# Recurrent-convolutional mixer, layer norm and top-4 SwiGLU mixture of experts

A Trainium2 kernel in raw Bass, and a series of changes to it. Each change is traced through the code, then its result is given.

The kernel projects the input into five pieces, runs a gated linear recurrence and a short convolution, multiplies by `w_out` into PSUM banks 0 to 3, and normalises the result into `xs`. A router then picks four experts per token, and the vector engine derives per-expert block counts, which it stores as running ends in `bounds`. The expert phase walks blocks of 32 slots: the tensor engine gathers rows, applies gate-up and down weights that the sync engine streams into `gu_buf` and `dn_buf`, and adds the results back into banks 0 to 3. Within each block the scalar and vector engines empty banks `HB`, `Y0`, `Y1` and `TB`, and a last normalisation writes the output. All order between engines comes from explicit semaphores, and in the expert phase most of them count one increment per block.

## The inputs

The reference program's inputs, by name, type and shape:

~~~text
x: float32 [1, 256, 1024]
w_in: float32 [1, 1024, 2560]
conv_w: float32 [1, 3, 512]
lru_conv_w: float32 [1, 4, 512]
lru_conv_b: float32 [1, 512]
w_rgate: float32 [1, 8, 64, 64]
b_rgate: float32 [1, 512]
w_igate: float32 [1, 8, 64, 64]
b_igate: float32 [1, 512]
lru_lambda: float32 [1, 512]
w_out: float32 [1, 1024, 1024]
ln1_g: float32 [1, 1024]
ln1_b: float32 [1, 1024]
w_router: float32 [1, 1024, 32]
b_router: float32 [1, 32]
w_gate_up: float32 [1, 32, 1024, 2048]
b_gate_up: float32 [1, 32, 2048]
w_down: float32 [1, 32, 1024, 1024]
b_down: float32 [1, 32, 1024]
ln2_g: float32 [1, 1024]
ln2_b: float32 [1, 1024]
~~~

## The kernel

This version passes the check below.

~~~python
from contextlib import ExitStack
import concourse.bass as bass
from concourse import mybir
F32 = mybir.dt.float32
BF16 = mybir.dt.bfloat16
I32 = mybir.dt.int32
U32 = mybir.dt.uint32
ALU = mybir.AluOpType
ACT = mybir.ActivationFunctionType
AX = mybir.AxisListType
P = 128
SLOTS = 32
GROUPS = P // SLOTS
LRU_C = 8.0
SWIGLU_LIMIT = 7.0
SWIGLU_ALPHA = 1.702
LN_EPS = 1e-5
TOP_K = 4
GELU_IN = 2.0 * (2.0 / 3.141592653589793) ** 0.5
GELU_CUBE = 0.044715
TINY = 1e-35
def trunk(nc, x, w_in, conv_w, lru_conv_w, lru_conv_b, w_rgate, b_rgate, w_igate, b_igate, lru_lambda, w_out,
          ln1_g, ln1_b, w_router, b_router, w_gate_up, b_gate_up, w_down, b_down, ln2_g, ln2_b, out):
    SEQ, D = x.shape[1], x.shape[2]
    KT = D // P
    TH = SEQ // P
    C = D // 2
    CT = C // P
    E = w_router.shape[2]
    F = w_down.shape[2]
    HD = w_rgate.shape[2]
    CW = conv_w.shape[1]
    LW = lru_conv_w.shape[1]
    alpha = (2.0 * x.shape[0]) ** 0.25
    assert (SEQ, D, E, F) == (256, 1024, 32, 1024) and 2 * HD == P
    QF = F // GROUPS
    MAXB = TOP_K * SEQ // SLOTS + E
    GC = 4
    DC = 2
    GK = KT // GC
    PIECE = 512
    RX, RG, CC, CH, CB = range(5)
    COLS = {RX: 3 * C, RG: 3 * C + C, CC: C, CH: 2 * C, CB: 0}
    with ExitStack() as ctx:
        def sb(name, shape, dt=F32):
            return ctx.enter_context(nc.sbuf_tensor(name, shape, dt))
        def sem(name):
            return ctx.enter_context(nc.semaphore(name))
        gu_buf = sb("gu_buf", [P, 2, KT, 2 * F])
        dn_buf = sb("dn_buf", [P, DC, GROUPS, D])
        xs = sb("xs", [P, TH, D])
        turned = sb("turned", [P, KT, SEQ])
        mix = sb("mix", [P, KT, SEQ])
        late = sb("late", [P, 2, D])
        wr = sb("wr", [P, KT, E])
        ident = sb("ident", [P, P])
        stack_ident = sb("stack_ident", [P, E])
        slot_iota = sb("slot_iota", [P, GROUPS, SLOTS])
        before = sb("before", [P, P], BF16)
        ones_bf = sb("ones_bf", [P, P], BF16)
        block_base = sb("block_base", [P, MAXB + 1])
        part_iota = sb("part_iota", [P, 1])
        b_rout = sb("b_rout", [P, E])
        onehot = sb("onehot", [P, TH, GROUPS, SLOTS])
        gated = sb("gated", [P, TH, P])
        back = sb("back", [P, TH * P])
        rows = sb("rows", [P, QF])
        rows_t = sb("rows_t", [P, 2, P])
        glu = sb("glu", [P, QF])
        lin = sb("lin", [P, QF])
        sig = sb("sig", [P, QF])
        act_t = sb("act_t", [P, 2, P])
        bias_sel = sb("bias_sel", [P, SLOTS])
        places = sb("places", [P, TH, E])
        gates = sb("gates", [P, TH, E])
        small = sb("small", [P, 384])
        bounds = sb("bounds", [1, E + 1], I32)
        expert_of = sb("expert_of", [1, P], I32)
        gates_t = sb("gates_t", [E, TH * P])
        w_piece = gu_buf[:, 1].rearrange("p (s a) (b n) -> p s (a b) n", s=4, n=PIECE)
        piece_slot = {RX: 0, RG: 1, CC: 2, CH: 3, CB: 0}
        w_out_v = gu_buf[:, 1, 2:6].rearrange("p a (b n) -> p (a b) n", n=D)
        scratch = dn_buf[:].rearrange("p m j n -> p (m j n)")
        at = [0]
        def take(n):
            at[0] += n
            return scratch[:, at[0] - n:at[0]]
        rx = take(CT * (SEQ + LW - 1)).rearrange("p (i t) -> p i t", i=CT)
        cv = take(CT * (SEQ + CW - 1)).rearrange("p (i t) -> p i t", i=CT)
        u, rgate, igate, rec, gel = [take(CT * SEQ).rearrange("p (i t) -> p i t", i=CT) for _ in range(5)]
        params_in = take(P)
        gel2 = rx[:, :, 0:SEQ]
        wr_bd = late[:, 0, 0:CT * P].rearrange("p (i n) -> p i n", i=CT)
        wi_bd = late[:, 1, 0:CT * P].rearrange("p (i n) -> p i n", i=CT)
        y_sb = mix[:].rearrange("p k t -> p (k t)")[:, 0:D]
        b_dn = mix[:].rearrange("p k t -> p (k t)")[0:E, D:2 * D]
        x1t = mix[:].rearrange("p k (h t) -> p h k t", h=TH)
        closed = act_t[:, 0, :]
        scaled_ident = act_t[:, 1, :]
        b_gu = turned[:].rearrange("p k t -> p (k t)")
        prm = small[:, 0:64]
        N_PRM = CT * (LW + CW + 4)
        off_lw, off_cw, off_lb, off_br, off_bi, off_lam = [CT * v for v in (0, LW, LW + CW, LW + CW + 1, LW + CW + 2, LW + CW + 3)]
        ps = ctx.enter_context(nc.psum_tensor("ps", [P, 8, 512], F32))
        HB, Y0, Y1, TB = 4, 5, 6, 7
        def half(bank, n):
            return ps[:, bank, 256 * n:256 * n + 256]
        S = {n: sem(n) for n in (
            "x_in0", "x_in1", "params_in", "matrices_in", "router_in", "wout_in0", "wout_in1", "ln1_in", "ln2_in", "bgu_in", "bdn_in", "stored",
            "ident_ok", "consts", "params_zero", "matrices_zero", "bgu_zero", "closed_zero",
            "params_ps", "params_ok", "xt_ps", "xt_act", "xt_dve", "proj", "rx_sb", "rg_sb", "cc_sb", "u_ok", "lam_ok", "lam_sig",
            "softplus_ok", "gates_ps", "gate_sb", "tanh_ok", "tanh_kept", "sqrt_ok", "gelu_in", "gelu_sig", "ch_used",
            "mix_lru", "mix_conv", "out_ps",
            "var_ok", "centred", "rstd_ok", "x1_ok", "x1t_ps", "x1t_act", "x1t_dve", "lpart_ps", "lpart_sb", "logits_ps", "exp_in", "exp_ok",
            "gates_ok", "gates_t_ps", "gates_t_ok", "sel_ok", "rank_ps", "closed_ok", "closed_ps", "bounds_ok", "acc_started",
            "onehot0", "rows0_ps", "rows0_sb", "rows0_t_ps",
            "rows_t_ok", "sel_bias", "h_ps", "onehot_ok", "y0_sb", "y1_sb", "back_sb", "rows_ps", "gated_ok", "back_ps", "act_ok",
            "act_t_ps", "rows_sb", "rows_t_ps", "act_t_sb", "y0_ps", "y_ps", "glu_ok", "lin_ok", "scaled_ok", "sig_ok",
            "acc_done", "fin_var", "fin_centred", "fin_rstd", "fin_ok", "dve_link", "pool_link")}
        w_in_s = [sem(f"w_in{i}") for i in range(5)]
        rx2_in = sem("rx2_in")
        gu_in = [[sem(f"gu_in{b}{c}") for c in range(GC)] for b in range(2)]
        dn_in = [sem(f"dn_in{c}") for c in range(DC)]
        gu_used = [sem(f"gu_used{c}") for c in range(GC - 1)] + [S["h_ps"]]
        dn_used = [sem("dn_used0"), S["y_ps"]]
        gu_src = w_gate_up[0].rearrange("e (k p) n -> e p k n", p=P)
        dn_src = w_down[0].rearrange("e (j m p) n -> e m p j n", p=P, m=DC)
        w_in_src = w_in[0].rearrange("(k p) n -> p k n", p=P)
        w_out_src = w_out[0].rearrange("(k p) n -> p k n", p=P)
        x_src = x[0].rearrange("(h p) d -> p h d", p=P)
        out_dst = out[0].rearrange("(h p) d -> p h d", p=P)
        block = ctx.enter_context(nc.Block())
        @block.sync
        def _(sp):
            def load_gu(e, b, c):
                return sp.dma_start(gu_buf[:, b, GK * c:GK * (c + 1), :], gu_src[e][:, GK * c:GK * (c + 1), :]).then_inc(gu_in[b][c], 16)
            def load_dn(e, c):
                return sp.dma_start(dn_buf[:, c], dn_src[e, c]).then_inc(dn_in[c], 16)
            for h in range(TH):
                sp.dma_start(xs[:, h, :], x_src[:, h, :]).then_inc(S[f"x_in{h}"], 16)
            sp.wait_ge(S["params_zero"], 1)
            row = 0
            for src, n in ((lru_conv_w[0].rearrange("k (i p) -> (k i) p", p=P), LW), (conv_w[0].rearrange("k (i p) -> (k i) p", p=P), CW),
                           (lru_conv_b[0].rearrange("(i p) -> i p", p=P), 1), (b_rgate[0].rearrange("(i p) -> i p", p=P), 1),
                           (b_igate[0].rearrange("(i p) -> i p", p=P), 1), (lru_lambda[0].rearrange("(i p) -> i p", p=P), 1)):
                sp.dma_start(params_in[row:row + n * CT, :], src).then_inc(S["params_in"], 16)
                row += n * CT
            half_p = PIECE // 2
            sp.dma_start(w_piece[:, piece_slot[RX], :, 0:half_p], w_in_src[:, :, COLS[RX]:COLS[RX] + half_p]).then_inc(w_in_s[RX], 16)
            sp.dma_start(w_piece[:, piece_slot[RX], :, half_p:], w_in_src[:, :, COLS[RX] + half_p:COLS[RX] + PIECE]).then_inc(rx2_in, 16)
            for i in (RG, CC, CH):
                sp.dma_start(w_piece[:, piece_slot[i]], w_in_src[:, :, COLS[i]:COLS[i] + PIECE]).then_inc(w_in_s[i], 16)
            sp.wait_ge(S["proj"], 1)
            sp.dma_start(w_piece[:, piece_slot[CB]], w_in_src[:, :, COLS[CB]:COLS[CB] + PIECE]).then_inc(w_in_s[CB], 16)
            for c in range(2):
                load_gu(0, 0, c)
            sp.wait_ge(S["proj"], 2)
            sp.dma_start(w_out_v[:, 0:CT], w_out_src[:, CT:KT]).then_inc(S["wout_in0"], 16)
            for c in range(2, GC):
                load_gu(0, 0, c)
            sp.wait_ge(S["gates_ps"], 2)
            sp.dma_start(late[:, 0, :], ln1_g[0:1, :].to_broadcast([P, D])).then_inc(S["ln1_in"], 16)
            sp.dma_start(late[:, 1, :], ln1_b[0:1, :].to_broadcast([P, D])).then_inc(S["ln1_in"], 16)
            sp.wait_ge(S["proj"], 3)
            sp.dma_start(w_out_v[:, CT:KT], w_out_src[:, 0:CT]).then_inc(S["wout_in1"], 16)
            sp.wait_ge(S["proj"], 4)
            load_gu(1, 1, 3)
            sp.wait_ge(S["proj"], 5)
            load_gu(1, 1, 0)
            sp.wait_ge(S["mix_lru"], 1)
            sp.wait_ge(S["mix_conv"], 2)
            for c in range(DC):
                load_dn(0, c)
            sp.wait_ge(S["bgu_zero"], 1)
            sp.dma_start(b_gu[0:E, :], b_gate_up[0]).then_inc(S["bgu_in"], 16)
            sp.wait_ge(S["out_ps"], 2 * TH)
            for c in (1, 2):
                load_gu(1, 1, c)
            sp.wait_ge(S["x1_ok"], 2 * TH)
            sp.dma_start(late[:, 0, :], ln2_g[0:1, :].to_broadcast([P, D])).then_inc(S["ln2_in"], 16)
            sp.dma_start(late[:, 1, :], ln2_b[0:1, :].to_broadcast([P, D])).then_inc(S["ln2_in"], 16)
            sp.wait_ge(S["lpart_ps"], 1)
            sp.dma_start(b_dn, b_down[0]).then_inc(S["bdn_in"], 16)
            sp.wait_ge(S["bounds_ok"], 1)
            def stream_gu(e, b):
                before_last = sp.value_load(bounds[0:1, bass.ds(e - 1, 1)], min_val=1, max_val=MAXB)
                for c in range(GC):
                    sp.wait_ge(gu_used[c], before_last)
                    sp.dma_start(gu_buf[:, b, GK * c:GK * (c + 1), :],
                                 gu_src[bass.ds(e, 1)].rearrange("o p k n -> p (o k) n")[:, GK * c:GK * (c + 1), :]).then_inc(gu_in[b][c], 16)
            def stream_dn(e):
                last = sp.value_load(bounds[0:1, bass.ds(e, 1)], min_val=1, max_val=MAXB)
                for c in range(DC):
                    sp.wait_ge(dn_used[c], last)
                    sp.dma_start(dn_buf[:, c], dn_src[bass.ds(e, 1), c].rearrange("o p j n -> p (o j) n")).then_inc(dn_in[c], 16)
            stream_gu(2, 0)
            stream_dn(1)
            with sp.Fori(1, E // 2 - 1) as pair:
                stream_dn(pair * 2)
                stream_gu(pair * 2 + 1, 1)
                stream_dn(pair * 2 + 1)
                stream_gu(pair * 2 + 2, 0)
            stream_dn(E - 2)
            stream_gu(E - 1, 1)
            stream_dn(E - 1)
            for h in range(TH):
                for c in range(2):
                    sp.wait_ge(S["fin_ok"], 2 * h + c + 1)
                    sp.dma_start(out_dst[:, h, 512 * c:512 * c + 512], xs[:, h, 512 * c:512 * c + 512]).then_inc(S["stored"], 16)
            sp.wait_ge(S["stored"], 16 * 2 * TH)
        @block.gpsimd
        def _(pool):
            links = [0]
            def link(ins):
                links[0] += 1
                ins.then_inc(S["pool_link"], 1)
                pool.wait_ge(S["pool_link"], links[0])
            nc.gpsimd.memset(params_in, 0.0).then_inc(S["params_zero"], 1)
            link(nc.gpsimd.memset(ident[:], 0.0))
            nc.gpsimd.affine_select(out=ident[:], in_=ident[:], compare_op=ALU.not_equal, fill=1.0, base=0,
                                    pattern=[[-1, P]], channel_multiplier=1).then_inc(S["ident_ok"], 1)
            nc.gpsimd.memset(late[:, 0, 0:CT * P], 0.0).then_inc(S["matrices_zero"], 1)
            nc.gpsimd.memset(late[:, 1, 0:CT * P], 0.0).then_inc(S["matrices_zero"], 1)
            nc.gpsimd.iota(slot_iota[:], pattern=[[0, GROUPS], [1, SLOTS]], base=0, channel_multiplier=0,
                           allow_small_or_imprecise_dtypes=True)
            nc.gpsimd.iota(block_base[:], pattern=[[SLOTS, MAXB + 1]], base=0, channel_multiplier=0,
                           allow_small_or_imprecise_dtypes=True)
            nc.gpsimd.iota(part_iota[:], pattern=[[0, 1]], base=0, channel_multiplier=1,
                           allow_small_or_imprecise_dtypes=True)
            link(nc.gpsimd.memset(gated[:, 0, :], 1.0))
            link(nc.gpsimd.affine_select(out=gated[:, 1, :], in_=gated[:, 0, :], compare_op=ALU.is_gt, fill=0.0, base=0,
                                         pattern=[[1, P]], channel_multiplier=-1))
            nc.gpsimd.tensor_copy(before[:], gated[:, 1, :])
            nc.gpsimd.tensor_copy(ones_bf[:], gated[:, 0, :])
            pool.wait_ge(S["ident_ok"], 1)
            nc.gpsimd.tensor_scalar(scaled_ident, ident[:], alpha, None, ALU.mult)
            nc.gpsimd.memset(closed, 0.0).then_inc(S["closed_zero"], 1)
            nc.gpsimd.memset(small[:, 380:382], -0.5).then_inc(S["consts"], 1)
            nc.gpsimd.memset(back[:], 0.0).then_inc(S["back_sb"], 1)
            pool.wait_ge(S["proj"], 5)
            nc.gpsimd.memset(b_gu, 0.0).then_inc(S["bgu_zero"], 1)
            for h in range(TH):
                pool.wait_ge(S["var_ok"], h + 1)
                nc.gpsimd.tensor_tensor(small[:, 374 + h:375 + h], small[:, 370 + h:371 + h], small[:, 380:381], ALU.pow).then_inc(S["rstd_ok"], 1)
            pool.wait_ge(S["lpart_ps"], 1)
            nc.gpsimd.memset(y_sb[:, 0:512], 0.0).then_inc(S["y0_sb"], 1)
            nc.gpsimd.memset(y_sb[:, 512:D], 0.0).then_inc(S["y1_sb"], 1)
            for h in range(TH):
                pool.wait_ge(S["fin_var"], h + 1)
                nc.gpsimd.tensor_tensor(small[:, 374 + h:375 + h], small[:, 370 + h:371 + h], small[:, 380:381], ALU.pow).then_inc(S["fin_rstd"], 1)
        @block.scalar
        def _(act):
            for b in (0, 2):
                act.wait_ge(S["xt_ps"], b + 1)
                nc.scalar.copy(turned[:, 2 * b:2 * b + 2, :], ps[:, b, :].rearrange("p (k t) -> p k t", k=2)).then_inc(S["xt_act"], 1)
            act.wait_ge(S["matrices_zero"], 2)
            for dst, src in ((wr_bd, w_rgate), (wi_bd, w_igate)):
                heads = src[0].rearrange("(i two) r c -> two r i c", two=2)
                for s in range(2):
                    act.dma_start(dst[HD * s:HD * (s + 1), :, HD * s:HD * (s + 1)], heads[s]).then_inc(S["matrices_in"], 16)
            act.dma_start(wr[:], w_router[0].rearrange("(k p) e -> p k e", p=P)).then_inc(S["router_in"], 16)
            act.dma_start(b_rout[:], b_router[0:1, :].to_broadcast([P, E])).then_inc(S["router_in"], 16)
            act.wait_ge(S["lam_ok"], 1)
            nc.scalar.activation(small[:, 80:84], small[:, 76:80], ACT.Sigmoid).then_inc(S["lam_sig"], 1)
            act.wait_ge(S["proj"], 1)
            for b in range(2):
                nc.scalar.copy(rx[:, 2 * b:2 * b + 2, LW - 1:], ps[:, 4 + b, :].rearrange("p (i t) -> p i t", i=2)).then_inc(S["rx_sb"], 1)
            act.wait_ge(S["proj"], 2)
            for b in range(2):
                nc.scalar.copy(gel[:, 2 * b:2 * b + 2, :], ps[:, 6 + b, :].rearrange("p (i t) -> p i t", i=2)).then_inc(S["rg_sb"], 1)
            for n, (dst, off) in enumerate(((rgate, off_br), (igate, off_bi))):
                act.wait_ge(S["gates_ps"], n + 1)
                act.wait_ge(S["params_ok"], 1)
                for i in range(CT):
                    nc.scalar.activation(dst[:, i, :], half(4 + 2 * n + i // 2, i % 2), ACT.Sigmoid,
                                         bias=prm[:, off + i:off + i + 1]).then_inc(S["gate_sb"], 1)
            act.wait_ge(S["softplus_ok"], 1)
            act.wait_ge(S["gate_sb"], CT)
            for i in range(CT):
                nc.scalar.activation(rgate[:, i, :], rgate[:, i, :], ACT.Tanh, scale=small[:, 64 + i:65 + i]).then_inc(S["tanh_ok"], 1)
            act.wait_ge(S["gelu_in"], 1)
            nc.scalar.activation(gel2, gel2, ACT.Sigmoid, scale=GELU_IN).then_inc(S["gelu_sig"], 1)
            act.wait_ge(S["tanh_kept"], 1)
            nc.scalar.activation(rgate, rgate, ACT.Sqrt).then_inc(S["sqrt_ok"], 1)
            act.wait_ge(S["proj"], 3)
            for b in range(2):
                nc.scalar.copy(cv[:, 2 * b:2 * b + 2, CW - 1:], ps[:, b, :].rearrange("p (i t) -> p i t", i=2)).then_inc(S["cc_sb"], 1)
            for n in range(3):
                act.wait_ge(S["x1t_ps"], n + 1)
                nc.scalar.copy(x1t[:, n // 2, CT * (n % 2):CT * (n % 2 + 1), :],
                               ps[:, 4 + n, :].rearrange("p (k t) -> p k t", k=CT)).then_inc(S["x1t_act"], 1)
            act.wait_ge(S["lpart_ps"], 1)
            nc.scalar.copy(glu[:], half(HB, 0)).then_inc(S["lpart_sb"], 1)
            act.wait_ge(S["exp_in"], 1)
            nc.scalar.activation(small[:, 128:192], small[:, 64:128], ACT.Sigmoid).then_inc(S["exp_ok"], 1)
            act.wait_ge(S["rows0_ps"], 1)
            nc.scalar.copy(rows[:], half(Y0, 0)).then_inc(S["rows0_sb"], 1)
            act.wait_ge(S["rows0_t_ps"], 1)
            nc.scalar.copy(rows_t[:], half(Y0, 0).rearrange("p (b s) -> p b s", b=2)).then_inc(S["rows_t_ok"], 1)
            act.wait_ge(S["gates_t_ps"], 1)
            nc.scalar.copy(gates_t[:], ps[0:E, TB, 0:SEQ]).then_inc(S["gates_t_ok"], 1)
            act.wait_ge(S["bounds_ok"], 1)
            n_blocks = act.value_load(bounds[0:1, E:E + 1], min_val=1, max_val=MAXB)
            with act.Fori(0, n_blocks) as g:
                now = g + 1
                act.wait_ge(S["glu_ok"], now)
                nc.scalar.activation(sig[:], glu[:], ACT.Sigmoid, scale=SWIGLU_ALPHA).then_inc(S["sig_ok"], 1)
                act.wait_ge(S["rows_ps"], now)
                nc.scalar.copy(rows[:], half(Y0, 0)).then_inc(S["rows_sb"], 1)
                act.wait_ge(S["back_ps"], now)
                nc.scalar.copy(back[:], half(Y1, 0)).then_inc(S["back_sb"], 1)
                act.wait_ge(S["rows_t_ps"], now)
                nc.scalar.copy(rows_t[:], half(HB, 0).rearrange("p (b s) -> p b s", b=2)).then_inc(S["rows_t_ok"], 1)
                act.wait_ge(S["y0_ps"], now)
                nc.scalar.copy(y_sb[:, 0:512], ps[:, Y0, :]).then_inc(S["y0_sb"], 1)
        @block.vector
        def _(dve):
            V = nc.vector
            links = [0]
            def link(ins):
                links[0] += 1
                ins.then_inc(S["dve_link"], 1)
                dve.wait_ge(S["dve_link"], links[0])
            V.memset(rx[:, :, 0:LW - 1], 0.0)
            V.memset(cv[:, :, 0:CW - 1], 0.0)
            for b in (1, 3):
                dve.wait_ge(S["xt_ps"], b + 1)
                V.tensor_copy(turned[:, 2 * b:2 * b + 2, :], ps[:, b, :].rearrange("p (k t) -> p k t", k=2)).then_inc(S["xt_dve"], 1)
            dve.wait_ge(S["params_ps"], 1)
            V.tensor_copy(prm, ps[:, TB, 0:64]).then_inc(S["params_ok"], 1)
            dve.wait_ge(S["consts"], 1)
            V.tensor_reduce(stack_ident[:], ident[:].rearrange("p (j e) -> p e j", e=E), AX.X, ALU.add)
            lam = prm[:, off_lam:off_lam + CT]
            t = [small[:, 72 + CT * i:72 + CT * (i + 1)] for i in range(6)]
            dve.wait_ge(S["params_ok"], 1)
            link(V.tensor_scalar(t[0], lam, -1.0, None, ALU.mult))
            link(V.tensor_tensor(t[1], t[0], lam, ALU.min))
            V.tensor_scalar(t[5], t[0], 0.0, None, ALU.max).then_inc(S["lam_ok"], 1)
            dve.wait_ge(S["lam_sig"], 1)
            link(V.tensor_scalar(t[3], t[2], -1.0, 2.0, ALU.mult, ALU.add))
            link(V.reciprocal(t[4], t[3]))
            link(V.tensor_tensor(t[0], t[2], t[4], ALU.mult))
            link(V.tensor_tensor(t[1], t[0], t[0], ALU.mult))
            link(V.memset(t[3], 1.0 / 17))
            for n in range(7, -1, -1):
                link(V.tensor_tensor(t[4], t[3], t[1], ALU.mult))
                link(V.tensor_scalar(t[3], t[4], 1.0 / (2 * n + 1), None, ALU.add))
            link(V.scalar_tensor_tensor(t[2], t[0], 2.0, t[3], ALU.mult, ALU.mult))
            link(V.tensor_tensor(t[4], t[2], t[5], ALU.add))
            V.tensor_scalar(small[:, 64:64 + CT], t[4], LRU_C / 2, None, ALU.mult).then_inc(S["softplus_ok"], 1)
            for b in range(2):
                dve.wait_ge(S["rx_sb"], b + 1)
                for k in range(LW - 1, -1, -1):
                    for i in (2 * b, 2 * b + 1):
                        w = prm[:, off_lw + CT * k + i:off_lw + CT * k + i + 1]
                        if k == LW - 1:
                            ins = V.tensor_scalar(u[:, i, :], rx[:, i, k:k + SEQ], w, prm[:, off_lb + i:off_lb + i + 1], ALU.mult, ALU.add)
                        else:
                            ins = V.scalar_tensor_tensor(u[:, i, :], rx[:, i, k:k + SEQ], w, u[:, i, :], ALU.mult, ALU.add)
                    if k:
                        link(ins)
                ins.then_inc(S["u_ok"], 1)
            dve.wait_ge(S["rg_sb"], 2)
            dve.wait_ge(S["u_ok"], 2)
            link(V.tensor_tensor(gel2, gel, gel, ALU.mult))
            link(V.tensor_scalar(gel2, gel2, GELU_CUBE, 1.0, ALU.mult, ALU.add))
            V.tensor_tensor(gel2, gel2, gel, ALU.mult).then_inc(S["gelu_in"], 1)
            dve.wait_ge(S["tanh_ok"], CT)
            link(V.tensor_scalar(rec, rgate, 1.0, None, ALU.add))
            V.tensor_scalar(rgate, rgate, TINY, None, ALU.max).then_inc(S["tanh_kept"], 1)
            link(V.reciprocal(rec, rec))
            dve.wait_ge(S["gate_sb"], 2 * CT)
            link(V.tensor_tensor(igate, igate, u, ALU.mult))
            dve.wait_ge(S["sqrt_ok"], 1)
            link(V.scalar_tensor_tensor(rgate, rgate, 2.0, rec, ALU.mult, ALU.mult))
            link(V.tensor_tensor(igate, igate, rgate, ALU.mult))
            link(V.tensor_scalar(rec, rec, 2.0, -1.0, ALU.mult, ALU.add))
            for i in range(CT):
                ins = V.tensor_tensor_scan(u[:, i, :], rec[:, i, :], igate[:, i, :], 0.0, ALU.mult, ALU.add)
            link(ins)
            dve.wait_ge(S["gelu_sig"], 1)
            link(V.tensor_tensor(gel, gel, gel2, ALU.mult))
            V.tensor_tensor(mix[:, CT:KT, :], u, gel, ALU.mult).then_inc(S["mix_lru"], 1)
            dve.wait_ge(S["proj"], 4)
            dve.wait_ge(S["cc_sb"], 2)
            for b in range(2):
                V.tensor_tensor(cv[:, 2 * b:2 * b + 2, CW - 1:], cv[:, 2 * b:2 * b + 2, CW - 1:],
                                ps[:, 2 + b, :].rearrange("p (i t) -> p i t", i=2), ALU.mult).then_inc(S["ch_used"], 1)
            dve.wait_ge(S["ch_used"], 2)
            for k in range(CW):
                for i in range(CT):
                    w = prm[:, off_cw + CT * k + i:off_cw + CT * k + i + 1]
                    if k == 0:
                        ins = V.tensor_scalar(mix[:, i, :], cv[:, i, k:k + SEQ], w, None, ALU.mult)
                    else:
                        ins = V.scalar_tensor_tensor(mix[:, i, :], cv[:, i, k:k + SEQ], w, mix[:, i, :], ALU.mult, ALU.add)
                link(ins)
            dve.wait_ge(S["proj"], 5)
            for b in range(2):
                V.tensor_tensor(mix[:, 2 * b:2 * b + 2, :], mix[:, 2 * b:2 * b + 2, :],
                                ps[:, 4 + b, :].rearrange("p (i t) -> p i t", i=2), ALU.mult).then_inc(S["mix_conv"], 1)
            stats = small[:, 336:360].rearrange("p (h c s) -> p h c s", h=TH, c=2)
            mv = small[:, 360:364].rearrange("p (h s) -> p h s", h=TH)
            def norm_stats(h, c):
                return V.bn_stats(stats[:, h, c, :], ps[:, 2 * h + c, :])
            def norm_variance(h, var_sem):
                link(V.bn_aggr(mv[:, h, :], stats[:, h, :, :]))
                V.tensor_scalar(small[:, 370 + h:371 + h], mv[:, h, 1:2], LN_EPS, None, ALU.add).then_inc(var_sem, 1)
            def normalise(chunks, centred_sem, rstd_sem, done_sem):
                for n in range(len(chunks) + 1):
                    if n < len(chunks):
                        h, c = chunks[n]
                        v = ps[:, 2 * h + c, :]
                        V.scalar_tensor_tensor(v, v, mv[:, h, 0:1], late[:, 0, 512 * c:512 * c + 512], ALU.subtract, ALU.mult).then_inc(centred_sem, 1)
                    if n:
                        h, c = chunks[n - 1]
                        dve.wait_ge(centred_sem, 2 * h + c + 1)
                        dve.wait_ge(rstd_sem, h + 1)
                        V.scalar_tensor_tensor(xs[:, h, 512 * c:512 * c + 512], ps[:, 2 * h + c, :], small[:, 374 + h:375 + h],
                                               late[:, 1, 512 * c:512 * c + 512], ALU.mult, ALU.add).then_inc(done_sem, 1)
            dve.wait_ge(S["ln1_in"], 32)
            for h in range(TH):
                for c in range(2):
                    dve.wait_ge(S["out_ps"], 2 * h + c + 1)
                    v = ps[:, 2 * h + c, :]
                    link(V.scalar_tensor_tensor(v, xs[:, h, 512 * c:512 * c + 512], alpha, v, ALU.mult, ALU.add))
                    ins = norm_stats(h, c)
                link(ins)
                norm_variance(h, S["var_ok"])
                normalise([(h, 0), (h, 1)], S["centred"], S["rstd_ok"], S["x1_ok"])
            dve.wait_ge(S["x1t_ps"], 4)
            V.tensor_copy(x1t[:, 1, CT:KT, :], ps[:, 7, :].rearrange("p (k t) -> p k t", k=CT)).then_inc(S["x1t_dve"], 1)
            lg = small[:, 0:64].rearrange("p (h e) -> p h e", h=TH)
            shifted = small[:, 64:128].rearrange("p (h e) -> p h e", h=TH)
            sg = small[:, 128:192].rearrange("p (h e) -> p h e", h=TH)
            sel = small[:, 192:256].rearrange("p (h e) -> p h e", h=TH)
            ex = small[:, 256:320].rearrange("p (h e) -> p h e", h=TH)
            top = small[:, 320:336].rearrange("p (h k) -> p h k", h=TH)
            idx = small[:, 336:352].bitcast(U32).rearrange("p (h k) -> p h k", h=TH)
            idxf = small[:, 352:368].rearrange("p (h k) -> p h k", h=TH)
            total = small[:, 368:370]
            eye_row = slot_iota[:, 0, :]
            dve.wait_ge(S["logits_ps"], 1)
            dve.wait_ge(S["router_in"], 32)
            dve.wait_ge(S["x1_ok"], 2 * TH)
            link(V.tensor_tensor(lg, ps[:, Y0, 0:TH * E].rearrange("p (h e) -> p h e", h=TH),
                                 b_rout[:].unsqueeze(1).to_broadcast([P, TH, E]), ALU.add))
            for h in range(TH):
                ins = V.max(top[:, h, :], lg[:, h, :])
            link(ins)
            for h in range(TH):
                ins = V.max_index(idx[:, h, :], top[:, h, :], lg[:, h, :])
            ins.then_inc(S["dve_link"], 1)
            links[0] += 1
            V.tensor_tensor(shifted, lg, top[:, :, 0:1].to_broadcast([P, TH, E]), ALU.subtract).then_inc(S["exp_in"], 1)
            dve.wait_ge(S["dve_link"], links[0])
            link(V.tensor_copy(idxf, idx))
            hits = onehot[:].rearrange("p h j s -> p (h j s)").rearrange("p (h e k) -> p h e k", h=TH, k=TOP_K)
            link(V.tensor_tensor(hits, eye_row.unsqueeze(1).unsqueeze(3).to_broadcast([P, TH, E, TOP_K]),
                                 idxf[:, :, 0:TOP_K].unsqueeze(2).to_broadcast([P, TH, E, TOP_K]), ALU.is_equal))
            link(V.tensor_reduce(sel, hits, AX.X, ALU.add))
            sel_bf = bias_sel[:].bitcast(BF16).rearrange("p (h e) -> p h e", h=TH)
            V.tensor_copy(sel_bf, sel).then_inc(S["sel_ok"], 1)
            dve.wait_ge(S["rank_ps"], 1)
            rank = ps[:, TB, 0:TH * E].rearrange("p (h e) -> p h e", h=TH)
            link(V.scalar_tensor_tensor(places[:], rank, 1.0, sel, ALU.add, ALU.mult))
            link(V.tensor_scalar(small[:, 372:374], places[:, :, 0], -1.0, None, ALU.add))
            for h in range(TH):
                ins = V.tensor_scalar(onehot[:, h], slot_iota[:], small[:, 372 + h:373 + h], None, ALU.is_equal)
            ins.then_inc(S["onehot0"], 1)
            V.tensor_copy(bias_sel[:], ident[:, 0:1].to_broadcast([P, SLOTS])).then_inc(S["sel_bias"], 1)
            dve.wait_ge(S["exp_ok"], 1)
            nb_i = small[:, 64:96].bitcast(I32)
            nb_s = small[:, 96:128].bitcast(I32)
            nb, ends, zero = small[:, 320:352], small[:, 64:96], small[:, 0:32]
            cnt = ps[:, TB, 2 * E:3 * E]
            link(V.tensor_scalar(nb_i, cnt, 1.0, SLOTS - 1.0, ALU.max, ALU.add))
            V.memset(zero, 0.0)
            V.memset(bounds[:, 0:1], 0)
            link(V.tensor_scalar(nb_s, nb_i, SLOTS.bit_length() - 1, None, ALU.logical_shift_right))
            link(V.tensor_copy(nb, nb_s))
            link(V.tensor_tensor_scan(ends, nb, zero, 0.0, ALU.add, ALU.add))
            V.tensor_copy(bounds[0:1, 1:E + 1], ends[0:1, :]).then_inc(S["bounds_ok"], 1)
            link(V.tensor_scalar(small[:, 96:128], ends, part_iota[:], None, ALU.is_le))
            dve.wait_ge(S["closed_zero"], 1)
            V.tensor_reduce(closed[:, 0:1], small[:, 96:128], AX.X, ALU.add).then_inc(S["closed_ok"], 1)
            link(V.tensor_scalar(ex, sg, -1.0, 1.0, ALU.mult, ALU.add))
            link(V.reciprocal(ex, ex))
            link(V.tensor_tensor(ex, ex, sg, ALU.mult))
            link(V.tensor_tensor(ex, ex, sel, ALU.mult))
            link(V.tensor_reduce(total, ex, AX.X, ALU.add))
            link(V.reciprocal(total, total))
            V.tensor_tensor(gates[:], ex, total.unsqueeze(2).to_broadcast([P, TH, E]), ALU.mult).then_inc(S["gates_ok"], 1)
            dve.wait_ge(S["closed_ps"], 1)
            link(V.tensor_scalar(expert_of[:], ps[0:1, Y1, 0:P], E - 1.0, None, ALU.min))
            link(V.tensor_tensor(nb, ends, nb, ALU.subtract))
            link(V.scalar_tensor_tensor(sel, nb.unsqueeze(1).to_broadcast([P, TH, E]), float(SLOTS), sel, ALU.mult, ALU.mult))
            link(V.scalar_tensor_tensor(places[:], places[:], -1.0, sel, ALU.add, ALU.add))
            def pick(base, column):
                for h in range(TH):
                    ins = V.tensor_scalar(onehot[:, h], slot_iota[:], base, column(h), ALU.add, ALU.is_equal)
                return ins
            dve.wait_ge(S["rows0_ps"], 1)
            n_blocks = dve.value_load(bounds[0:1, E:E + 1], min_val=1, max_val=MAXB)
            with dve.Fori(0, n_blocks) as g:
                now = g + 1
                e = dve.value_load(expert_of[0:1, bass.ds(g, 1)], min_val=0, max_val=E - 1)
                e_next = dve.value_load(expert_of[0:1, bass.ds(now, 1)], min_val=0, max_val=E - 1)
                for h in range(TH):
                    ins = V.tensor_scalar(gated[:, h, :], onehot[:, h].rearrange("p j s -> p (j s)"), gates[:, h, bass.ds(e, 1)], None, ALU.mult)
                ins.then_inc(S["gated_ok"], 1)
                dve.wait_ge(S["gated_ok"], now)
                pick(block_base[:, bass.ds(now, 1)], lambda h: places[:, h, bass.ds(e_next, 1)]).then_inc(S["onehot_ok"], 1)
                dve.wait_ge(S["h_ps"], now)
                V.tensor_scalar(glu[:], half(HB, 0), SWIGLU_LIMIT, None, ALU.min).then_inc(S["glu_ok"], 1)
                V.tensor_scalar(lin[:], half(HB, 1), SWIGLU_LIMIT, -SWIGLU_LIMIT, ALU.min, ALU.max).then_inc(S["lin_ok"], 1)
                dve.wait_ge(S["lin_ok"], now)
                V.scalar_tensor_tensor(lin[:], lin[:], 1.0, glu[:], ALU.add, ALU.mult).then_inc(S["scaled_ok"], 1)
                dve.wait_ge(S["scaled_ok"], now)
                dve.wait_ge(S["sig_ok"], now)
                V.tensor_tensor(lin[:], lin[:], sig[:], ALU.mult).then_inc(S["act_ok"], 1)
                V.tensor_copy(bias_sel[:], ident[:, bass.ds(e_next, 1)].to_broadcast([P, SLOTS])).then_inc(S["sel_bias"], 1)
                dve.wait_ge(S["act_t_ps"], now)
                V.tensor_copy(act_t[:], half(TB, 0).rearrange("p (b s) -> p b s", b=2)).then_inc(S["act_t_sb"], 1)
                dve.wait_ge(S["y_ps"], now)
                V.tensor_copy(y_sb[:, 512:D], ps[:, Y1, :]).then_inc(S["y1_sb"], 1)
            dve.wait_ge(S["ln2_in"], 32)
            for c in range(2):
                for h in range(TH):
                    dve.wait_ge(S["acc_done"], TH * c + h + 1)
                    ins = norm_stats(h, c)
                    if c:
                        link(ins)
                        norm_variance(h, S["fin_var"])
            normalise([(h, c) for h in range(TH) for c in range(2)], S["fin_centred"], S["fin_rstd"], S["fin_ok"])
        @block.tensor
        def _(pe):
            T = nc.tensor
            pe.wait_ge(S["ident_ok"], 1)
            for h in range(TH):
                pe.wait_ge(S[f"x_in{h}"], 16)
                for k in range(KT):
                    ins = T.transpose(ps[:, k // 2, 256 * (k % 2) + P * h:256 * (k % 2) + P * (h + 1)], xs[:, h, P * k:P * (k + 1)], ident[:])
                    if k % 2 and h == TH - 1:
                        ins.then_inc(S["xt_ps"], 1)
            def project(i, banks):
                pe.wait_ge(w_in_s[i], 16)
                for c in range(CT):
                    if i == RX and c == CT // 2:
                        pe.wait_ge(S["params_in"], 16 * 6)
                        T.transpose(ps[:, TB, 0:P], params_in, ident[:]).then_inc(S["params_ps"], 1)
                        pe.wait_ge(rx2_in, 16)
                    for k in range(KT):
                        ins = T.matmul(half(banks[c // 2], c % 2), w_piece[:, piece_slot[i], k, P * c:P * (c + 1)], turned[:, k, :],
                                       start=(k == 0), stop=(k == KT - 1))
                ins.then_inc(S["proj"], 1)
            pe.wait_ge(S["xt_act"], 2)
            pe.wait_ge(S["xt_dve"], 2)
            project(RX, (4, 5))
            pe.wait_ge(S["params_ok"], 1)
            project(RG, (6, 7))
            pe.wait_ge(S["u_ok"], 2)
            pe.wait_ge(S["matrices_in"], 64)
            pe.wait_ge(S["rx_sb"], 2)
            pe.wait_ge(S["rg_sb"], 2)
            for n, wt in enumerate((wr_bd, wi_bd)):
                for i in range(CT):
                    ins = T.matmul(half(4 + 2 * n + i // 2, i % 2), wt[:, i, :], u[:, i, :], start=True, stop=True)
                ins.then_inc(S["gates_ps"], 1)
            project(CC, (0, 1))
            project(CH, (2, 3))
            pe.wait_ge(S["gate_sb"], CT)
            project(CB, (4, 5))
            pe.wait_ge(S["mix_lru"], 1)
            pe.wait_ge(S["wout_in0"], 16)
            pe.wait_ge(S["cc_sb"], 2)
            pe.wait_ge(S["ch_used"], 2)
            def mixer_out(n, h, c, k):
                return T.matmul(ps[:, 2 * h + c, :], mix[:, k, P * h:P * (h + 1)], w_out_v[:, n, 512 * c:512 * c + 512],
                                start=(n == 0), stop=(n == KT - 1))
            for n in range(CT):
                for h in range(TH):
                    for c in range(2):
                        mixer_out(n, h, c, CT + n)
            pe.wait_ge(S["mix_conv"], 2)
            pe.wait_ge(S["wout_in1"], 16)
            for h in range(TH):
                for c in range(2):
                    for n in range(CT):
                        ins = mixer_out(CT + n, h, c, n)
                    ins.then_inc(S["out_ps"], 1)
            def start_sum(h):
                for c in range(2):
                    T.matmul(ps[:, 2 * h + c, :], scaled_ident, xs[:, h, 512 * c:512 * c + 512],
                             start=True, stop=False, skip_group_check=True)
            pe.wait_ge(S["gate_sb"], 2 * CT)
            pe.wait_ge(S["router_in"], 32)
            per = KT // GROUPS
            for h in range(TH):
                for c in range(2):
                    pe.wait_ge(S["x1_ok"], 2 * h + c + 1)
                    for k in range(CT):
                        ins = T.transpose(ps[:, 4 + 2 * h + c, P * k:P * (k + 1)], xs[:, h, P * (CT * c + k):P * (CT * c + k + 1)], ident[:])
                    ins.then_inc(S["x1t_ps"], 1)
                if h == 0:
                    start_sum(h)
                    pe.wait_ge(S["x1t_act"], 2)
                else:
                    pe.wait_ge(S["x1t_act"], 3)
                    pe.wait_ge(S["x1t_dve"], 1)
                for m in range(per):
                    for j in range(GROUPS):
                        ins = T.matmul(ps[SLOTS * j:SLOTS * (j + 1), HB, P * h:P * (h + 1)], wr[:, per * j + m, :], x1t[:, h, per * j + m, :],
                                       start=(m == 0), stop=(m == per - 1))
            ins.then_inc(S["lpart_ps"], 1)
            pe.wait_ge(S["lpart_sb"], 1)
            for h in range(TH):
                ins = T.matmul(ps[:, Y0, E * h:E * (h + 1)], glu[:, P * h:P * (h + 1)], stack_ident[:], start=True, stop=True)
            ins.then_inc(S["logits_ps"], 1)
            start_sum(1)
            pe.wait_ge(S["sel_ok"], 1)
            sel_bf = bias_sel[:].bitcast(BF16).rearrange("p (h e) -> p h e", h=TH)
            T.matmul(ps[:, TB, 0:E], before[:], sel_bf[:, 0, :], start=True, stop=True)
            T.matmul(ps[:, TB, E:2 * E], ones_bf[:], sel_bf[:, 0, :], start=True, stop=False)
            T.matmul(ps[:, TB, E:2 * E], before[:], sel_bf[:, 1, :], start=False, stop=True)
            T.matmul(ps[:, TB, 2 * E:3 * E], ones_bf[:], sel_bf[:, 0, :], start=True, stop=False)
            T.matmul(ps[:, TB, 2 * E:3 * E], ones_bf[:], sel_bf[:, 1, :], start=False, stop=True).then_inc(S["rank_ps"], 1)
            def gather():
                for h in range(TH):
                    for j in range(GROUPS):
                        ins = T.matmul(ps[SLOTS * j:SLOTS * (j + 1), Y0, 0:QF], onehot[:, h, 0, :], xs[:, h, QF * j:QF * (j + 1)],
                                       start=(h == 0), stop=(h == TH - 1))
                return ins
            def turn(bank, src):
                for b in range(2):
                    ins = T.transpose(ps[:, bank, P * b:P * (b + 1)], src[:, P * b:P * (b + 1)], ident[:])
                return ins
            def combine(c):
                return [T.matmul(ps[:, 2 * h + c, :], back[:, P * h:P * (h + 1)], y_sb[:, 512 * c:512 * c + 512],
                                 start=False, stop=False, skip_group_check=True) for h in range(TH)]
            pe.wait_ge(S["onehot0"], 1)
            gather().then_inc(S["rows0_ps"], 1)
            pe.wait_ge(S["rows0_sb"], 1)
            for b in range(2):
                ins = T.transpose(ps[:, Y0, P * b:P * (b + 1)], rows[:, P * b:P * (b + 1)], ident[:])
            ins.then_inc(S["rows0_t_ps"], 1)
            pe.wait_ge(S["closed_ok"], 1)
            T.transpose(ps[:, Y1, 0:P], closed, ident[:]).then_inc(S["closed_ps"], 1)
            pe.wait_ge(S["bgu_in"], 16)
            def turn_gates():
                pe.wait_ge(S["gates_ok"], 1)
                for h in range(TH):
                    ins = T.transpose(ps[0:E, TB, P * h:P * (h + 1)], gates[:, h, :], ident[:])
                ins.then_inc(S["gates_t_ps"], 1)
            def expert_block(now, after, b, loads, dn_loads, first=False):
                pe.wait_ge(S["rows_t_ok"], now)
                pe.wait_ge(S["sel_bias"], now)
                for j in range(GROUPS):
                    T.matmul(ps[SLOTS * j:SLOTS * (j + 1), HB, :], bias_sel[:],
                             b_gu.rearrange("p (two n) -> p two n", two=2)[:, :, QF * j:QF * (j + 1)], start=True, stop=False)
                for c in range(GC):
                    pe.wait_ge(gu_in[b][c], loads)
                    for k in range(GK * c, GK * (c + 1)):
                        for j in range(GROUPS):
                            ins = T.matmul(ps[SLOTS * j:SLOTS * (j + 1), HB, :],
                                           rows_t[:, k % 2, SLOTS * (k // 2):SLOTS * (k // 2 + 1)],
                                           gu_buf[:, b, k, :].rearrange("p (two n) -> p two n", two=2)[:, :, QF * j:QF * (j + 1)],
                                           start=False, stop=(k == KT - 1))
                    if c < GC - 1:
                        ins.then_inc(gu_used[c], 1)
                    if first and c == 1:
                        turn_gates()
                ins.then_inc(S["h_ps"], 1)
                pe.wait_ge(S["onehot_ok"], now)
                pe.wait_ge(S["y0_sb"], now)
                gather().then_inc(S["rows_ps"], 1)
                pe.wait_ge(S["back_sb"], now)
                combine(0)
                pe.wait_ge(S["y1_sb"], now)
                combine(1)
                pe.wait_ge(S["gated_ok"], now)
                turn(Y1, gated[:].rearrange("p h n -> p (h n)")).then_inc(S["back_ps"], 1)
                pe.wait_ge(S["act_ok"], now)
                turn(TB, lin).then_inc(S["act_t_ps"], 1)
                pe.wait_ge(S["rows_sb"], now)
                turn(HB, rows).then_inc(S["rows_t_ps"], 1)
                pe.wait_ge(S["back_sb"], after)
                pe.wait_ge(S["act_t_sb"], now)
                for m in range(DC):
                    pe.wait_ge(dn_in[m], dn_loads)
                    for c in range(2):
                        for j in range(GROUPS):
                            ins = T.matmul(ps[SLOTS * j:SLOTS * (j + 1), Y0 + c, :], act_t[:, m, SLOTS * j:SLOTS * (j + 1)],
                                           dn_buf[:, m, j, 512 * c:512 * c + 512], start=(m == 0), stop=(m == DC - 1))
                        if m == DC - 1 and c == 0:
                            ins.then_inc(S["y0_ps"], 1)
                    if m == 0:
                        ins.then_inc(dn_used[0], 1)
                ins.then_inc(S["y_ps"], 1)
            def expert(e, b, loads, dn_loads):
                first = pe.value_load(bounds[0:1, bass.ds(e, 1)], min_val=1, max_val=MAXB - 1)
                end = pe.value_load(bounds[0:1, bass.ds(e + 1, 1)], min_val=1, max_val=MAXB)
                with pe.Fori(first, end) as g:
                    expert_block(g + 1, g + 2, b, loads, dn_loads)
            expert_block(1, 2, 0, 16, 16, first=True)
            pe.wait_ge(S["bounds_ok"], 1)
            end = pe.value_load(bounds[0:1, 1:2], min_val=1, max_val=MAXB)
            with pe.If(end > 1):
                with pe.Fori(1, end) as g:
                    expert_block(g + 1, g + 2, 0, 16, 16)
            with pe.Fori(0, E // 2 - 1) as pair:
                expert(pair * 2 + 1, 1, (pair + 1) * 16, (pair * 2 + 2) * 16)
                expert(pair * 2 + 2, 0, (pair + 2) * 16, (pair * 2 + 3) * 16)
            pe.wait_ge(S["bdn_in"], 16)
            pe.wait_ge(S["gates_t_ok"], 1)
            for h in range(TH):
                for c in range(2):
                    T.matmul(ps[:, 2 * h + c, :], gates_t[:, P * h:P * (h + 1)], b_dn[:, 512 * c:512 * c + 512],
                             start=False, stop=False, skip_group_check=True)
            with pe.Fori(E - 1, E) as e:
                expert(e, 1, E // 2 * 16, E * 16)
            n_blocks = pe.value_load(bounds[0:1, E:E + 1], min_val=1, max_val=MAXB)
            pe.wait_ge(S["y0_sb"], n_blocks + 1)
            pe.wait_ge(S["back_sb"], n_blocks + 1)
            for c in range(2):
                if c:
                    pe.wait_ge(S["y1_sb"], n_blocks + 1)
                for ins in combine(c):
                    ins.then_inc(S["acc_done"], 1)
_INS = ["x", "w_in", "conv_w", "lru_conv_w", "lru_conv_b", "w_rgate", "b_rgate", "w_igate", "b_igate", "lru_lambda", "w_out",
        "ln1_g", "ln1_b", "w_router", "b_router", "w_gate_up", "b_gate_up", "w_down", "b_down", "ln2_g", "ln2_b"]
def kernel(**inputs):
    import numpy as _np
    import concourse.bacc as _bacc
    from concourse.bass_utils import run_bass_kernel_spmd as _run
    nc = _bacc.Bacc("TRN2", target_bir_lowering=False, num_devices=1)
    arrays, args = {}, []
    for name in _INS:
        a = _np.ascontiguousarray(inputs[name])
        arrays[f"in_{name}_dram"] = a
        args.append(nc.dram_tensor(f"in_{name}_dram", a.shape, mybir.dt.from_np(a.dtype), kind="ExternalInput").ap())
    shape = _np.shape(inputs["x"])
    args.append(nc.dram_tensor("out_0_dram", shape, F32, kind="ExternalOutput").ap())
    trunk(nc, *args)
    r = _run(nc, [arrays], core_ids=[0])
    return r.results[0]["out_0_dram"]
~~~

## The check

Each version is built for the chip and then run in the instruction-level simulator with its race detector on. The run must end, and the outputs must be finite and agree with the reference within bounds. A version can fail by a data race (a PSUM bank conflict among them), a semaphore race, a deadlock, NaN or inf, wrong values, a read of memory that it has not written, or a refusal by the build. The simulator fills memory that was never written with NaN and refuses most reads of bytes that still belong to an earlier tile.

## Change 1, to the kernel above

~~~diff
--- before.py
+++ after.py
@@ -537,6 +537,10 @@
         def _(pe):
             T = nc.tensor
             pe.wait_ge(S["ident_ok"], 1)
+            def keep_warm(bank, n):
+                for _ in range(n):
+                    T.matmul(ps[:, bank, 0:P], ident[:], ident[:], start=True, stop=True)
+            keep_warm(TB, 5)
             for h in range(TH):
                 pe.wait_ge(S[f"x_in{h}"], 16)
                 for k in range(KT):
@@ -554,6 +558,7 @@
                         ins = T.matmul(half(banks[c // 2], c % 2), w_piece[:, piece_slot[i], k, P * c:P * (c + 1)], turned[:, k, :],
                                        start=(k == 0), stop=(k == KT - 1))
                 ins.then_inc(S["proj"], 1)
+            keep_warm(TB, 7)
             pe.wait_ge(S["xt_act"], 2)
             pe.wait_ge(S["xt_dve"], 2)
             project(RX, (4, 5))
@@ -598,6 +603,8 @@
             per = KT // GROUPS
             for h in range(TH):
                 for c in range(2):
+                    if h and c == 0:
+                        keep_warm(Y0, 5)
                     pe.wait_ge(S["x1_ok"], 2 * h + c + 1)
                     for k in range(CT):
                         ins = T.transpose(ps[:, 4 + 2 * h + c, P * k:P * (k + 1)], xs[:, h, P * (CT * c + k):P * (CT * c + k + 1)], ident[:])
@@ -606,6 +613,7 @@
                     start_sum(h)
                     pe.wait_ge(S["x1t_act"], 2)
                 else:
+                    keep_warm(Y0, 3)
                     pe.wait_ge(S["x1t_act"], 3)
                     pe.wait_ge(S["x1t_dve"], 1)
                 for m in range(per):
@@ -613,6 +621,7 @@
                         ins = T.matmul(ps[SLOTS * j:SLOTS * (j + 1), HB, P * h:P * (h + 1)], wr[:, per * j + m, :], x1t[:, h, per * j + m, :],
                                        start=(m == 0), stop=(m == per - 1))
             ins.then_inc(S["lpart_ps"], 1)
+            keep_warm(Y1, 1)
             pe.wait_ge(S["lpart_sb"], 1)
             for h in range(TH):
                 ins = T.matmul(ps[:, Y0, E * h:E * (h + 1)], glu[:, P * h:P * (h + 1)], stack_ident[:], start=True, stop=True)
@@ -638,8 +647,10 @@
             def combine(c):
                 return [T.matmul(ps[:, 2 * h + c, :], back[:, P * h:P * (h + 1)], y_sb[:, 512 * c:512 * c + 512],
                                  start=False, stop=False, skip_group_check=True) for h in range(TH)]
+            keep_warm(Y1, 4)
             pe.wait_ge(S["onehot0"], 1)
             gather().then_inc(S["rows0_ps"], 1)
+            keep_warm(Y1, 2)
             pe.wait_ge(S["rows0_sb"], 1)
             for b in range(2):
                 ins = T.transpose(ps[:, Y0, P * b:P * (b + 1)], rows[:, P * b:P * (b + 1)], ident[:])
@@ -647,6 +658,7 @@
             pe.wait_ge(S["closed_ok"], 1)
             T.transpose(ps[:, Y1, 0:P], closed, ident[:]).then_inc(S["closed_ps"], 1)
             pe.wait_ge(S["bgu_in"], 16)
+            keep_warm(HB, 1)
             def turn_gates():
                 pe.wait_ge(S["gates_ok"], 1)
                 for h in range(TH):
@@ -676,6 +688,8 @@
                 gather().then_inc(S["rows_ps"], 1)
                 pe.wait_ge(S["back_sb"], now)
                 combine(0)
+                pe.wait_ge(S["act_ok"], now)
+                turn(TB, lin).then_inc(S["act_t_ps"], 1)
                 pe.wait_ge(S["y1_sb"], now)
                 combine(1)
                 pe.wait_ge(S["gated_ok"], now)
~~~

The change adds dummy `keep_warm` matmuls into `TB`, `Y0`, `Y1` and `HB` at several points of the tensor engine's stream, and adds in `expert_block` a `turn(TB, lin)` that increments `act_t_ps` after `combine(0)`. Two things are to be checked: whether every bank given to `keep_warm` holds nothing still to be read, and whether `act_t_ps` reaching `now` means all of that block's writes to `TB` are finished.

`keep_warm(TB, 5)` and `keep_warm(TB, 7)` run before `params_in` is transposed into `TB`, so that bank is still empty. Both `Y0` calls follow the wait for `x1t_act` at 2, which covers the copies out of banks 4 and 5. The `Y1` calls follow `x1t_act` at 3, the copy out of bank 6, and precede the transpose of `closed`. The `HB` call follows `lpart_sb`. The dummy matmuls destroy nothing.

`expert_block` now contains `turn(TB, lin)` twice, and each ends in `.then_inc(S["act_t_ps"], 1)`. In block 1 the first raises the count to 1, so `dve.wait_ge(S["act_t_ps"], now)` passes and the copy into `act_t` reads `half(TB, 0)`. The tensor engine meanwhile goes through `combine(1)` and the turn of `gated` to the second `turn(TB, lin)`. Its waits on the way, `y1_sb`, `gated_ok` and `act_ok`, do not depend on that copy, and `act_t_sb` is awaited only afterwards.

Write and read meet in bank 7 on all partitions. The Trainium skill's "PSUM — Partial Sum Buffer" page counts that as a collision.

Verdict: it fails with a data race.

Result: the version failed with a data race.

~~~text
PsumBankConflict: PSUM bank conflict (core 0): DVE READ(ps) and the earlier PE WRITE(ps) both use PSUM bank 7, partitions 0-31, and nothing orders them: the earlier instruction is PE instruction #355 and engine DVE is only synchronized with PE instructions through #349. Two engines may not access one 2048-byte PSUM bank within the same 32-partition quadrant at the same time, reads included and whether or not their bytes overlap (here partitions 0-127 on PE and 0-127 on DVE): the bank is one single-ported RAM per partition and the hardware does not arbitrate. On trn2 the NEFF runs to completion and NRT reports TRAINIUM_NC_ERROR_TYPE_PSUM_COLLISION (NRT_EXEC_COMPLETED_WITH_ERR, code 1004), a colliding read can return corrupted data and a colliding Activation or DVE write is mostly dropped; measured for every pairing of a PE write, an Activation read or write and a DVE read or write in one block, clean across quadrants and across banks. Order the two with a semaphore wait, or put them on different banks. (neuron-cc's scheduler fences such pairs, in a pass concourse does not run; Tile serializes the accesses to each PSUM bank.)
[cut]
~~~

## Change 2, to the kernel above

~~~diff
--- before.py
+++ after.py
@@ -442,7 +442,7 @@
             eye_row = slot_iota[:, 0, :]
             dve.wait_ge(S["logits_ps"], 1)
             dve.wait_ge(S["router_in"], 32)
-            dve.wait_ge(S["x1_ok"], 2 * TH)
+            dve.wait_ge(S["x1_ok"], 2)
             link(V.tensor_tensor(lg, ps[:, Y0, 0:TH * E].rearrange("p (h e) -> p h e", h=TH),
                                  b_rout[:].unsqueeze(1).to_broadcast([P, TH, E]), ALU.add))
             for h in range(TH):
@@ -461,6 +461,10 @@
             link(V.tensor_reduce(sel, hits, AX.X, ALU.add))
             sel_bf = bias_sel[:].bitcast(BF16).rearrange("p (h e) -> p h e", h=TH)
             V.tensor_copy(sel_bf, sel).then_inc(S["sel_ok"], 1)
+            dve.wait_ge(S["exp_ok"], 1)
+            link(V.tensor_scalar(ex, sg, -1.0, 1.0, ALU.mult, ALU.add))
+            link(V.reciprocal(ex, ex))
+            link(V.tensor_tensor(ex, ex, sg, ALU.mult))
             dve.wait_ge(S["rank_ps"], 1)
             rank = ps[:, TB, 0:TH * E].rearrange("p (h e) -> p h e", h=TH)
             link(V.scalar_tensor_tensor(places[:], rank, 1.0, sel, ALU.add, ALU.mult))
@@ -469,10 +473,9 @@
                 ins = V.tensor_scalar(onehot[:, h], slot_iota[:], small[:, 372 + h:373 + h], None, ALU.is_equal)
             ins.then_inc(S["onehot0"], 1)
             V.tensor_copy(bias_sel[:], ident[:, 0:1].to_broadcast([P, SLOTS])).then_inc(S["sel_bias"], 1)
-            dve.wait_ge(S["exp_ok"], 1)
             nb_i = small[:, 64:96].bitcast(I32)
             nb_s = small[:, 96:128].bitcast(I32)
-            nb, ends, zero = small[:, 320:352], small[:, 64:96], small[:, 0:32]
+            nb, ends, zero = small[:, 320:352], small[:, 64:96], small[:, 128:160]
             cnt = ps[:, TB, 2 * E:3 * E]
             link(V.tensor_scalar(nb_i, cnt, 1.0, SLOTS - 1.0, ALU.max, ALU.add))
             V.memset(zero, 0.0)
~~~

The change lowers the router's `x1_ok` wait to 2, adds the `exp_ok` wait and three `ex` instructions ahead of the `rank_ps` wait, and moves `zero` to `small[:, 128:160]`. Two things are to be checked: whether all reads of `mv` by `normalise` finish before the router overwrites that part of `small`, and whether `sg` holds the sigmoids at each instruction that reads it.

`normalise` reads `mv` at `small[:, 360:364]`, and the router's `idxf` later covers 352 to 367. Before the router the vector engine waits for `x1t_ps` at 4, and the tensor engine makes the fourth increment only after `x1_ok` at 4. Each `x1_ok` increment follows its centring read of `mv`. All those reads are therefore over, and the lower count of 2 loses nothing.

`sg` is `small[:, 128:192]`, and its columns 128 to 159 are the half for `h` = 0. Those of the three early `ex` instructions that read it do so after `exp_ok`, while it holds sigmoids. Then `V.memset(zero, 0.0)` clears exactly those 32 columns, because `zero` is now `small[:, 128:160]`.

The three original `ex` lines still follow `closed_ok`. For `h` = 0 they recompute 1 - 0 = 1, its reciprocal 1, and 1 times 0 = 0, which replaces the early result. Multiplied by `sel` and summed, `total` is 0 in that column on all 128 partitions. `link(V.reciprocal(total, total))` makes it infinite, and the `gates` product reads that infinity and multiplies it by 0, which gives NaN.

Verdict: it produces NaN or inf.

Result: the version produced NaN or inf.

~~~text
NonfiniteError: small has 4096 nonfinite elements, 50%
~~~

## Change 3, to the kernel above

~~~diff
--- before.py
+++ after.py
@@ -680,15 +680,14 @@
                 combine(1)
                 pe.wait_ge(S["gated_ok"], now)
                 turn(Y1, gated[:].rearrange("p h n -> p (h n)")).then_inc(S["back_ps"], 1)
-                pe.wait_ge(S["act_ok"], now)
-                turn(TB, lin).then_inc(S["act_t_ps"], 1)
                 pe.wait_ge(S["rows_sb"], now)
                 turn(HB, rows).then_inc(S["rows_t_ps"], 1)
-                pe.wait_ge(S["back_sb"], after)
                 pe.wait_ge(S["act_t_sb"], now)
                 for m in range(DC):
                     pe.wait_ge(dn_in[m], dn_loads)
                     for c in range(2):
+                        if m == 0 and c == 1:
+                            pe.wait_ge(S["back_sb"], after)
                         for j in range(GROUPS):
                             ins = T.matmul(ps[SLOTS * j:SLOTS * (j + 1), Y0 + c, :], act_t[:, m, SLOTS * j:SLOTS * (j + 1)],
                                            dn_buf[:, m, j, 512 * c:512 * c + 512], start=(m == 0), stop=(m == DC - 1))
~~~

The change removes the `act_ok` wait and the `turn(TB, lin)` that increments `act_t_ps` from `expert_block`, and moves the `back_sb` wait to just before the first down-projection matmuls into `Y1`. Two things are to be checked: whether `Y0` and `Y1` have been copied out before the down projection writes each, and whether `act_t_ps` reaches the count the vector engine waits for in every block.

`Y0` holds the gathered rows until the scalar engine's copy, and `rows_sb` at `now` is awaited before the down projection. `Y1` holds the turned `gated`, and `back_sb` at `after` now stands just ahead of the first matmuls with `c` = 1. Both banks are copied out before they are rewritten.

The removed turn was the only increment of `act_t_ps`. In block 1 the vector engine would wait for 1 at a count of 0, while the tensor engine waits for `act_t_sb`, which that vector copy increments: a deadlock.

A race comes earlier in the tensor stream. `turn(HB, rows)` stands ahead of the wait for `act_t_sb`, and the removed `act_ok` wait held it behind the vector reads of `HB`. What remains is `rows_sb`, which follows `sig`, which follows `glu_ok`. That covers the read of `half(HB, 0)` only. The `lin` instruction reads `half(HB, 1)` afterwards, and no wait of the tensor engine ahead of the transposes implies `lin_ok`. The transposes write other columns of bank 4, but the Trainium skill's "PSUM — Partial Sum Buffer" page makes one bank and quadrant a collision whatever the columns.

Verdict: it fails with a data race.

Result: the version failed with a data race.

~~~text
PsumBankConflict: PSUM bank conflict (core 0): PE WRITE(ps) and the earlier DVE READ(ps) both use PSUM bank 4, partitions 0-31, and nothing orders them: the earlier instruction is DVE instruction #143 and engine PE is only synchronized with DVE instructions through #142. Two engines may not access one 2048-byte PSUM bank within the same 32-partition quadrant at the same time, reads included and whether or not their bytes overlap (here partitions 0-127 on DVE and 0-127 on PE): the bank is one single-ported RAM per partition and the hardware does not arbitrate. On trn2 the NEFF runs to completion and NRT reports TRAINIUM_NC_ERROR_TYPE_PSUM_COLLISION (NRT_EXEC_COMPLETED_WITH_ERR, code 1004), a colliding read can return corrupted data and a colliding Activation or DVE write is mostly dropped; measured for every pairing of a PE write, an Activation read or write and a DVE read or write in one block, clean across quadrants and across banks. Order the two with a semaphore wait, or put them on different banks. (neuron-cc's scheduler fences such pairs, in a pass concourse does not run; Tile serializes the accesses to each PSUM bank.)
[cut]
~~~
